# A change to a kernel

A Trainium2 kernel in raw Bass. Each change is traced through the code before it is run; then its result is given, and at the end why.

## The inputs

From the reference program:

~~~python
D_MODEL = 2048
BATCH = 1
SEQ = 256
DEPTH = 2
N_EVEN = (DEPTH + 1) // 2
N_ODD = DEPTH // 2
RMS_EPS = 1e-6
HG_HEADS = 8
HG_KDIM = 128
HG_VDIM = D_MODEL // 2 // HG_HEADS
HG_CHUNK = 64
HG_K_TOTAL = HG_HEADS * HG_KDIM
HG_V_TOTAL = HG_HEADS * HG_VDIM
SB_HEADS = 8
SB_HEAD_DIM = D_MODEL // 2 // SB_HEADS
SB_BLOCK = 128
SB_TOTAL = SB_HEADS * SB_HEAD_DIM
AB_SIZES = (HG_K_TOTAL, HG_K_TOTAL, HG_V_TOTAL, HG_V_TOTAL, SB_TOTAL, SB_TOTAL, SB_TOTAL)
AB_IN_DIM = sum(AB_SIZES)
AB_SPLITS = tuple(int(v) for v in np.cumsum(AB_SIZES)[:-1])
MIX_WIDTH = HG_V_TOTAL + SB_TOTAL
POOL_WINDOWS = (2, 4, 8, 16)
N_POOL_GROUPS = len(POOL_WINDOWS)
POOL_GROUP = D_MODEL // N_POOL_GROUPS
FFN_HIDDEN = -(-8 * D_MODEL // (3 * 256)) * 256
kernel_name = 'hgrn2_stickbreak_pool_hybrid'
_drawn_inputs = setup_inputs
def setup_inputs(seed: int = 0) -> dict:
    key = jax.random.key(seed)
    ks = jax.random.split(key, 14)
    f32 = jnp.float32
    nrm = lambda k, shape, fan_in: jax.random.normal(k, shape, f32) * (fan_in ** -0.5)
    return {
        'x': jax.random.normal(ks[0], (BATCH, SEQ, D_MODEL), f32),
        'mix_norm': 1.0 + 0.02 * jax.random.normal(ks[1], (DEPTH, D_MODEL), f32),
        'ffn_norm': 1.0 + 0.02 * jax.random.normal(ks[2], (DEPTH, D_MODEL), f32),
        'final_norm': 1.0 + 0.02 * jax.random.normal(ks[3], (D_MODEL,), f32),
        'ab_w_in': nrm(ks[4], (N_EVEN, D_MODEL, AB_IN_DIM), D_MODEL),
        'lb_logits': 0.1 * jax.random.normal(ks[5], (N_EVEN + 1, HG_K_TOTAL), f32),
        'hg_out_norm': 1.0 + 0.02 * jax.random.normal(ks[6], (N_EVEN, HG_VDIM), f32),
        'ab_w_out': nrm(ks[7], (N_EVEN, MIX_WIDTH, D_MODEL), MIX_WIDTH),
        'pool_w': nrm(ks[8], (N_ODD, N_POOL_GROUPS, POOL_GROUP, POOL_GROUP), POOL_GROUP),
        'pool_scale': 1.0 + 0.02 * jax.random.normal(ks[9], (N_ODD, D_MODEL), f32),
        'ffn_w_gate': nrm(ks[10], (DEPTH, D_MODEL, FFN_HIDDEN), D_MODEL),
        'ffn_w_up': nrm(ks[11], (DEPTH, D_MODEL, FFN_HIDDEN), D_MODEL),
        'ffn_w_down': nrm(ks[12], (DEPTH, FFN_HIDDEN, D_MODEL), FFN_HIDDEN),
    }
def setup_inputs(seed=0):
    import zlib
    import numpy as np
    out = dict(_drawn_inputs(seed))
    spreads = {}
    factors = {'mix_norm': 2.741,
     'ffn_norm': 3.272,
     'final_norm': 2.939,
     'lb_logits': 8.0,
     'hg_out_norm': 6.301,
     'pool_scale': 4.78}
    for name, (base, spread) in spreads.items():
        noise = np.random.default_rng([zlib.crc32(name.encode()), seed]).standard_normal(out[name].shape)
        drawn = base * np.exp(spread * noise) if base else spread * noise
        out[name] = __import__('jax').numpy.asarray(drawn.astype(out[name].dtype))
    for name, factor in factors.items():
        out[name] = (out[name] * factor).astype(out[name].dtype)
    return out
~~~

## The kernel

This version passes the check below. Parts that the changes do not touch are left out, as marked.

~~~python
from contextlib import ExitStack, contextmanager
from dataclasses import dataclass
import concourse.bass as bass
from concourse import mybir
F32 = mybir.dt.float32
F32R = mybir.dt.float32r
U32 = mybir.dt.uint32
ALU = mybir.AluOpType
ACT = mybir.ActivationFunctionType
AX = mybir.AxisListType
P = 128
TOKENS = 256
D = 2048
DT = D // P
FFN = 5632
HEADS = 8
PAIRS = HEADS // 2
EPS = 1e-6
RING = 4
AHEAD = 3
COLS = 256
# ... lines 22 to 28 stand in the diff
SPILL = 16
HG_LINKS = 30
LEVELS = 7
S_V, J_V = (0, 12), (0, 5)
S_QK, J_QK = (4, 8, 16, 20), (1, 3, 6, 8)
HG_SLOTS, HG_JOBS = 8, 4
S_HG, J_HG = 24, 10
X_HG = 2 * PAIRS
S_OUTB, J_OUTB = S_HG + HG_SLOTS * PAIRS, J_HG + HG_JOBS * PAIRS
# ... lines 38 to 45 stand in the diff
SLOTS, JOBS = S_FFN1 + FFN_SLOTS, J_FFN1 + FFN_JOBS
T_OUT, T_H0 = 0, 4
T_POOL = T_H0 + UNIT_ALL
T_MIX = T_POOL + 4
T_H1 = T_MIX + 4
T_HIDDEN = (T_H0, T_H1)
N_MIX0, N_FFN0, N_MIX1, N_FFN1, N_FINAL = range(5)
V_MIX, V_FFN, V_LB, V_HGN, V_ALL = 0, 32, 64, 80, 81
# ... lines 54 to 98 stand in the diff
assert LAYERS[0][-1].down[-1][0] + 1 == S_POOL and LAYERS[1][-1].down[-1][0] + 1 == SLOTS
assert LAYERS[0][-1].j_down + 4 == J_POOL and LAYERS[1][-1].j_down + 4 == JOBS
BLOCK_OF = {k + i: (k, i) for groups in LAYERS for g in groups for k in g.blocks for i in range(BLOCK)}
@dataclass
class Place:
    at: int
    free: int
    lap: int
def places():
    free = [(s % RING, s + 1) for s in range(S_FFN0 - RING, S_FFN0)]
    laps, out, s = [S_FFN0 // RING] * RING, {}, S_FFN0
    def take():
        at, lo = free.pop(0)
# ... lines 112 to 123 left out
PLACES = places()
SOURCE = (0, 0, 2, 0, 1, 3)
def split_at(t):
    return t % RING if t < S_FFN0 else (t - S_FFN0) % AHEAD
# ... lines 128 to 133 left out
class Count:
    def __init__(self, base, stride=0, i=0):
        self.base, self.stride, self.i = base, stride, i
    def __add__(self, k):
        return Count(self.base + k, self.stride, self.i)
    def times(self, k):
        return Count(self.base * k, self.stride * k, self.i)
    def lap(self):
        return Count(self.base // RING, self.stride // RING, self.i)
    @property
    def place(self):
        assert self.stride % RING == 0
        return self.base % RING
    @property
    def parity(self):
        assert self.stride % 2 == 0
        return self.base % 2
    @property
    def value(self):
        return self.base + self.i * self.stride if self.stride else self.base
# ... lines 154 to 159 left out
        self.eng, self.sem, self.base, self.n, self.used = eng, sem, 0, 0, 0
# ... lines 161 to 181 left out
def trunk(nc, x, mix_norm, ffn_norm, final_norm, ab_w_in, lb_logits, hg_out_norm, ab_w_out,
          pool_w, pool_scale, w_gate, w_up, w_down, out):
    with ExitStack() as ctx:
        def sb(name, shape, dt=F32):
            return ctx.enter_context(nc.sbuf_tensor(name, shape, dt))
        def sem(name):
            return ctx.enter_context(nc.semaphore(name))
# ... lines 189 to 191 left out
        hi = sb("hi", [P, RING, SLOT], F32R)
        lo = sb("lo", [P, RING, SLOT], F32R)
        xn = sb("xn", [P, 2, D])
        act = sb("act", [P, DT, 2, TOKENS], F32R)
        mid = sb("mid", [P, DT, 2, TOKENS], F32R)
# ... lines 197 to 204 left out
        norms = sb("norms", [P, 5, 2])
# ... lines 206 to 214 left out
        def pair(a):
# ... lines 216 to 234 left out
        g_of = work[:, 0:2048].rearrange("p (u h d) -> p u h d", u=2, h=2)
# ... lines 236 to 248 left out
        main = ctx.enter_context(nc.psum_tensor("main", [P, 4, 512], F32))
# ... lines 250 to 254 left out
        bank_a, bank_b = main[:, 0:2, :], main[:, 2:4, :]
# ... lines 256 to 262 left out
        hi_ready = sem("hi_ready")
# ... lines 264 to 281 left out
        lo_ready = sem("lo_ready")
        job_emptied = sem("job_emptied")
        row_rstd = sem("row_rstd")
# ... lines 285 to 292 left out
        level_kept = sem("level_kept")
        f_ready = sem("f_ready")
        hg_o = sem("hg_o")
        hg_out = sem("hg_out")
# ... lines 297 to 302 stand in the diff
        w_T = sem("w_T")
        sb_pv = sem("sb_pv")
        z_done = sem("z_done")
        level_done = sem("level_done")
# ... lines 307 to 314 left out
        turned = sem("turned")
        turn_hi = sem("turn_hi")
        turn_taken = sem("turn_taken")
# ... lines 318 to 324 left out
        a_ready = sem("a_ready")
        up_kept = sem("up_kept")
# ... lines 327 to 339 left out
        def _(sp):
# ... lines 341 to 344 left out
            def load(s, src, depth):
# ... lines 346 to 348 left out
                sp.dma_start(dst, src).then_inc(raw_loaded[s.place], 16)
            def block_rows(w, row, depth, col):
                return w[row:row + depth * P, bass.ds(col, COLS)].rearrange("(k p) c -> p k c", p=P)
            def wide_rows(w, row, col, depth=4):
                return w[row:row + depth * P, col:col + WIDE].rearrange("(k p) c -> p k c", p=P)
# ... lines 354 to 358 left out
            sp.dma_start(first_half(0), wide_rows(ab_w_in[0], 0, VB, 2)).then_inc(raw_first, 16)
            load_x(1)
            sp.dma_start(first_half(1), wide_rows(ab_w_in[0], 2 * P, VB, 2)).then_inc(raw_loaded[0], 16)
# ... lines 362 to 374 left out
            with sp.Fori(1, PAIRS + 1) as p:
                for n, part in enumerate((FA, QA, IA, GA)):
# ... lines 377 to 379 left out
            for s0, row in ((S_OUTB, 1024), (S_OUTA, 0)):
                for m in range(4):
                    for i in range(2):
                        load(Count(s0 + 2 * m + i), wide_rows(ab_w_out[0], row + WIDE * i, WIDE * m), 4)
            def place(p, src):
                sp.wait_ge(lo_ready, p.free)
# ... lines 386 to 392 stand in the diff
            for layer, groups in enumerate(LAYERS):
# ... lines 394 to 413 stand in the diff
                            else:
                                sp.dma_start(across, final_norm.partition_broadcast(P)).then_inc(final_loaded, 16)
            for h in range(2):
                for n, (a, b) in enumerate(((0, 3 * WIDE), (3 * WIDE, D))):
                    sp.wait_ge(out_scaled[2 * h + n], 1)
                    sp.dma_start(out[0, h * P:(h + 1) * P, a:b], xn[:, h, a:b]).then_inc(out_stored, 16)
            sp.wait_ge(out_stored, 4 * 16)
        @block.gpsimd
        def _(pool):
# ... lines 423 to 452 left out
            pool.wait_ge(job_emptied, LAYERS[0][-1].j_down)
            pool.wait_ge(slot_used, LAYERS[0][-1].x + 2)
# ... lines 455 to 479 left out
        def _(sc):
# ... lines 481 to 486 left out
            def prepare(t):
                if t in BLOCK_OF:
                    s0, i = BLOCK_OF[t]
                    p = PLACES[s0][SOURCE[i]]
                    if i in SUM_FOR:
                        sc.wait_ge(sum_made, BLOCK_SUMS * block_index(s0) + SUM_FOR[i])
                    else:
                        sc.wait_ge(raw_loaded[p.at], 16 * p.lap)
                else:
                    p = PLACES[t][0]
                    sc.wait_ge(raw_loaded[p.at], 16 * p.lap)
                sc.wait_ge(slot_used, split_free(t))
                copy(hi[:, split_at(t), :], raw[:, p.at, :]).then_inc(hi_ready, 1)
# ... lines 500 to 612 left out
            def take_hi(k, dst, gain):
                sc.wait_ge(turned, k + 1)
# ... lines 615 to 621 left out
            def take_hidden(layer, u, u_local):
                take_hi(T_HIDDEN[layer] + u, mid[:, 4 * u_local:4 * u_local + 4, 0, :], None)
            def take_x(k, m, gain):
                take_hi(k, act[:, 4 * m:4 * m + 4, 0, :], gain + 4 * m)
# ... lines 626 to 630 left out
            def row_root(norm):
                sc.wait_ge(row_sum, norm)
                root(norms[:, norm, :], norms[:, norm, :], 1.0 / D).then_inc(row_rms, 1)
            def keep_x(k, m, gain, layer):
                sc.wait_ge(turned, k + 1)
# ... lines 636 to 652 left out
            for j in range(8):
# ... lines 654 to 657 left out
                if j % 2:
                    sc.wait_ge(job_emptied, J_OUTA + j // 2 + 1)
                    square(N_FFN0, j // 2)
                elif j > 0:
                    keep_x(T_OUT + j // 2 - 1, j // 2 - 1, V_FFN, 0)
            def squash(out_, in_, norm, h, used):
                need(sc, sig_used, used)
                sigmoid(out_, in_, norms[:, norm, h:h + 1]).then_inc(gate_sig, 1)
            def unit_out(s, bank_, norm, used):
                sc.wait_ge(slot_used, s + 1)
                for h in range(2):
# ... lines 669 to 677 stand in the diff
                    if b == 0:
                        row_root(N_FFN0)
                        keep_x(T_OUT + 3, 3, V_FFN, 0)
                else:
                    if b == 0:
                        keep_x(T_MIX + 2, 2, V_FFN + DT, 1)
                        sc.wait_ge(x_mixed, GROUPS)
                        square(N_FFN1, GROUPS - 1)
                    if b == 1:
                        keep_x(T_MIX + 3, 3, V_FFN + DT, 1)
                        row_root(N_FFN1)
                if b == 2:
                    sums_hi(layer, 0)
                if b == 4:
                    sums_hi(layer, 1)
            for layer, groups in enumerate(LAYERS):
                norm = (N_FFN0, N_FFN1)[layer]
                if layer == 1:
                    for g in range(GROUPS):
                        prepare(S_POOL + g + AHEAD)
                        if g == 0:
                            row_root(N_MIX1)
                            take_x(T_POOL + 3, 3, V_MIX + DT)
                        else:
                            if g > 1:
# ... lines 703 to 718 stand in the diff
                                sc.wait_ge(slot_used, s + 1)
                                copy(c11, bank_x).then_inc(p1_kept, 1)
                            prepare(s + AHEAD)
                        for i in range(2):
                            prepare(g.x + i + AHEAD)
                        for b in range(4):
                            s = g.ups[1] + b
                            if b == 0:
                                sc.wait_ge(gate_ready, 4 * g.pair + 1)
                                squash(sig[:, 0, :], c11, norm, 0, used)
                            if b == 1:
                                sc.wait_ge(gate_ready, 4 * g.pair + 2)
                                squash(sig[:, 0, :], sig[:, 1, :], norm, 1, used + 1)
                            if b == 2:
                                for h in range(2):
                                    sc.wait_ge(gate_ready, 4 * g.pair + 3 + h)
# ... lines 735 to 762 stand in the diff
            sc.wait_ge(row_rstd, N_FINAL + 1)
            sc.wait_ge(x_gained, 3)
            nc.scalar.mul(xn[:, 1, 0:3 * WIDE], xn[:, 1, 0:3 * WIDE],
                          norms[:, N_FINAL, 1:2]).then_inc(out_scaled[2], 1)
        @block.vector
        def _(ve):
            V = nc.vector
            chain = Chain(ve, dve_chain)
            def mul(out_, a, b):
                return V.tensor_tensor(out_, a, b, ALU.mult)
            def split(s):
                need(ve, hi_ready, s + 1)
                V.tensor_tensor(lo[:, s.place, :], raw[:, s.place, :], hi[:, s.place, :].bitcast(F32),
                                ALU.subtract).then_inc(lo_ready, 1)
            def prepare(t):
                ve.wait_ge(hi_ready, t + 1)
                s0, i = BLOCK_OF.get(t, (t, 0))
                at = [p.at for p in PLACES[s0]]
                src = raw[:, at[SOURCE[i]], :]
                V.tensor_tensor(lo[:, split_at(t), :], src, hi[:, split_at(t), :].bitcast(F32), ALU.subtract
                                ).then_inc(lo_ready, 1)
                if t not in BLOCK_OF:
                    return
                def add(a, b):
                    V.tensor_tensor(raw[:, at[a], :], raw[:, at[a], :], raw[:, at[b], :], ALU.add
                                    ).then_inc(sum_made, 1)
                def loaded(n):
                    ve.wait_ge(raw_loaded[at[n]], 16 * PLACES[s0][n].lap)
                if i == 0:
                    loaded(1)
                    add(0, 1)
                    loaded(2)
                    add(1, 2)
                if i == 1:
                    add(0, 2)
                if i == 2:
                    loaded(3)
                    ve.wait_ge(sum_made, BLOCK_SUMS * block_index(s0) + 3)
                    add(3, 0)
            def empty(out_, s, job, crosses):
                need(ve, cross_ready, crosses + 1)
                V.tensor_tensor(out_, bank(job)[:, :, 0:TOKENS], cross, ALU.add).then_inc(job_emptied, 1)
            def divide(a, job):
                need(ve, job_emptied, job + 1)
                mul(a, a, rstd2).then_inc(divided, 1)
            def add_residual(s, bank_, m):
                need(ve, slot_used, s + 1)
                xs = xn[:, :, WIDE * m:WIDE * (m + 1)]
                V.tensor_tensor(xs, xs, bank_, ALU.add).then_inc(job_emptied, 1)
# ... lines 812 to 1027 left out
            def take_hidden(layer, u, u_local):
                take_lo(T_HIDDEN[layer] + u, mid[:, 4 * u_local:4 * u_local + 4, :, :], None)
            def take_x(k, m, gain):
                take_lo(k, act[:, 4 * m:4 * m + 4, :, :], gain + 4 * m)
# ... lines 1032 to 1065 left out
            def gate_out(layer, u, slot_of, norm, k):
                ve.wait_ge(turned, k)
                for h in range(2):
                    ve.wait_ge(gate_sig, 2 * (UNIT_ALL * layer + u) + h + 1)
                    ins = scaled(g_of[:, slot_of, h, :], bank_a[:, h, :], norm, h, sig[:, h, :])
                    if h == 0:
                        chain.link(ins)
                ins.then_inc(job_emptied, 1)
            def up_out(s, slot_of, norm):
                need(ve, slot_used, s + 1)
                chain.settle()
                for h in range(2):
                    ins = scaled(g_of[:, slot_of, h, :], bank_b[:, h, :], norm, h, g_of[:, slot_of, h, :])
                    if h == 0:
                        chain.link(ins)
                ins.then_inc(job_emptied, 1)
            def keep_z(g):
# ... lines 1083 to 1091 left out
                ins.then_inc(job_emptied, 1)
            def mix_in(g):
                ve.wait_ge(mix_done, g + 1)
                xs = xn[:, :, WIDE * g:WIDE * (g + 1)]
                V.tensor_tensor(xs, xs, aux[:, 0:2, :], ALU.add).then_inc(x_mixed, 1)
# ... lines 1097 to 1104 left out
            ve.wait_ge(job_emptied, J_OUTA)
# ... lines 1106 to 1114 left out
            def start_of_layer(layer, b, norm):
                if layer == 0:
                    if b == 0:
                        sum_rows(norm)
                        keep_x(T_OUT + 3, 3, 0)
                        invert(norm)
                else:
                    if b == 0:
                        keep_x(T_MIX + 2, 2, 1)
                        mix_in(GROUPS - 1)
                    if b == 1:
                        keep_x(T_MIX + 3, 3, 1)
                        sum_rows(norm)
                        invert(norm)
                if b == 1:
                    sums_of(layer, 0)
                if b == 2:
                    sums_lo(layer, 0)
                if b == 3:
                    sums_of(layer, 1)
                if b == 4:
                    sums_lo(layer, 1)
            for layer, groups in enumerate(LAYERS):
                norm = (N_FFN0, N_FFN1)[layer]
                if layer == 1:
                    ve.wait_ge(scale_loaded, 16)
                    for g in range(GROUPS):
                        if g > 0:
                            keep_z(g)
                            prepare(S_POOL + g + AHEAD)
                            if g > 1:
                                keep_x(T_MIX + g - 2, g - 2, 1)
                            mix_in(g - 1)
                        else:
                            sum_rows(N_MIX1)
                            invert(N_MIX1)
                            ve.wait_ge(row_rstd, N_MIX1 + 1)
# ... lines 1152 to 1165 stand in the diff
                        ve.wait_ge(p1_kept, g.pair + 1)
                        ve.wait_ge(slot_used, g.x + 1)
                        chain.link(V.tensor_tensor(e, bank_q6, c11, ALU.subtract))
                        prepare(g.x + 1 + AHEAD)
                        chain.settle()
                        chain.link(V.tensor_tensor(g_of[:, 1, 0, :], bank_q5, e, ALU.add))
                        chain.link(V.tensor_tensor(e, e, bank_p7, ALU.subtract))
                        for b in range(4):
                            s = g.ups[1] + b
                            if b == 0:
                                ve.wait_ge(slot_used, g.x + 2)
                                V.tensor_tensor(c11, bank_x, c11, ALU.add).then_inc(gate_ready, 1)
                                chain.settle()
                                V.tensor_tensor(c21, bank_q4, e, ALU.subtract).then_inc(gate_ready, 1)
                                V.tensor_tensor(g_of[:, 1, 0, :], g_of[:, 1, 0, :], bank_q3, ALU.add).then_inc(gate_ready, 1)
                                V.tensor_tensor(e, bank_q5, e, ALU.add).then_inc(gate_ready, 1)
                                ve.wait_ge(gate_sig, u0 + 1)
                                scaled(sig[:, 0, :], c11, norm, 0, sig[:, 0, :]).then_inc(gates_out, 1)
                                ve.wait_ge(up_kept, g.pair + 1)
                                ve.wait_ge(gates_out, g.pair + 1)
                                mul(g_of[:, 0, 0, :], g_of[:, 0, 0, :], sig[:, 0, :]).then_inc(sig_used, 1)
                            if b == 1:
                                ve.wait_ge(gate_sig, u0 + 2)
                                chain.link(scaled(c21, c21, norm, 1, sig[:, 0, :]))
                                chain.settle()
                                mul(g_of[:, 0, 1, :], g_of[:, 0, 1, :], c21).then_inc(sig_used, 1)
                            if b == 2:
                                for h in range(2):
                                    ve.wait_ge(gate_sig, u0 + 3 + h)
                                    ins = scaled(g_of[:, 1, h, :], g_of[:, 1, h, :], norm, h, sig[:, h, :])
                                    if h == 0:
                                        chain.link(ins)
                                ins.then_inc(sig_used, 1)
                            if b == 3:
                                ve.wait_ge(sig_used, 3 * g.pair + 3)
# ... lines 1201 to 1233 stand in the diff
                                xs = xn[:, h, WIDE * (m - 1):WIDE * m]
                                ins = mul(xs, xs, across[:, WIDE * (m - 1):WIDE * m])
                                if h == 0:
                                    chain.link(ins)
# ... lines 1238 to 1240 left out
            ve.wait_ge(row_rstd, N_FINAL + 1)
# ... lines 1242 to 1245 left out
            ve.wait_ge(job_emptied, JOBS)
            for h in range(2):
                xs = xn[:, h, 3 * WIDE:]
# ... lines 1249 to 1251 left out
        def _(pe):
            mm = nc.tensor.matmul
            def slot(s, job, rhs, k0, depth, first, last):
# ... lines 1255 to 1257 left out
                for c in range(2):
                    for n in range(depth):
                        at = n * COLS + c * P
# ... lines 1261 to 1264 left out
                ins.then_inc(slot_used, 1)
# ... lines 1266 to 1302 left out
            def wide(s, o2, lhs, k0, first, last):
                pe.wait_ge(hi_ready, s + 1)
                at = split_at(s)
                for c in range(2):
                    for h in range(2):
                        for n in range(4):
                            w_hi = hi[:, at, n * WIDE:(n + 1) * WIDE]
                            mm(o2[:, h, :], lhs[:, k0 + n, c, h * P:(h + 1) * P], w_hi,
                               start=(first and c == 0 and n == 0), stop=False)
                pe.wait_ge(lo_ready, s + 1)
                for h in range(2):
                    for n in range(4):
                        w_lo = lo[:, at, n * WIDE:(n + 1) * WIDE]
                        ins = mm(o2[:, h, :], lhs[:, k0 + n, 0, h * P:(h + 1) * P], w_lo, start=False,
                                 stop=(last and n == 3))
                ins.then_inc(slot_used, 1)
# ... lines 1319 to 1322 left out
            def product(s, o, a, first, last):
                pe.wait_ge(hi_ready, s + 1)
                at = split_at(s)
# ... lines 1326 to 1334 left out
            def wide_tiles(s, job, lhs, k0, tiles):
                at = split_at(s)
                for n in tiles:
                    w_hi, w_lo = (a[:, at, n * WIDE:(n + 1) * WIDE] for a in (hi, lo))
                    for h in range(2):
                        o = bank(Count(job))[:, h, :]
                        t_hi, t_lo = (lhs[:, k0 + n, c, h * P:(h + 1) * P] for c in range(2))
# ... lines 1342 to 1345 left out
            def natural(s, job, k0, first, last):
# ... lines 1347 to 1349 left out
                for n in range(DEPTH):
                    w_hi, w_lo = (a[:, s.place, n * COLS:(n + 1) * COLS] for a in (hi, lo))
                    for h in range(2):
                        o = bank(job)[:, h, 0:COLS]
                        t_hi, t_lo = (act[:, k0 + n, c, h * P:(h + 1) * P] for c in range(2))
# ... lines 1355 to 1462 left out
            def turn_wide(k, src):
                need(pe, turn_taken, k)
                for d in range(4):
                    for h in range(2):
                        at = (d % 2) * TOKENS + h * P
                        ins = turn(aux[:, 2 + d // 2, at:at + P], src[:, h, d * P:(d + 1) * P])
                ins.then_inc(turned, 1)
            def turn_hidden(layer, u, slot_of):
                turn_wide(T_HIDDEN[layer] + u, g_of[:, slot_of])
            def turn_xn(k, m):
                turn_wide(k, xn[:, :, WIDE * m:WIDE * (m + 1)])
            def mix(g):
                if g == 0:
                    pe.wait_ge(windows_made, 2 * GROUPS)
                pe.wait_ge(job_emptied, J_POOL + g + 1)
# ... lines 1478 to 1481 left out
                mm(aux[:, 1, :], window[:, g, P:2 * P], Z[:, 0, :], start=False, stop=True).then_inc(mix_done, 1)
# ... lines 1483 to 1486 left out
            for j in range(8):
                wide_job(S_OUTA + j, J_OUTA + j // 2, mid, 4 * (j % 2), j % 2 == 0, j % 2 == 1)
                if j % 2 == 0 and j > 0:
                    pe.wait_ge(job_emptied, J_OUTA + j // 2)
                    turn_xn(T_OUT + j // 2 - 1, j // 2 - 1)
            def a_tiles(r, h):
                return [act[:, 4 * r:4 * r + 4, c, h * P:(h + 1) * P] for c in range(2)]
            def sum_tiles(k, u, h):
                return [sums[k][c][:, u, :, h, :] for c in range(2)]
            def gate_block(g, k):
                s, start, end = g.blocks[k], k == 0, k == 1
# ... lines 1498 to 1503 stand in the diff
            def start_of_layer(layer, b):
                if layer == 0 and b == 0:
                    pe.wait_ge(job_emptied, J_FFN0)
                    turn_xn(T_OUT + 3, 3)
                if layer == 1 and b == 0:
                    pe.wait_ge(x_mixed, GROUPS - 1)
                    turn_xn(T_MIX + 2, 2)
                    mix(GROUPS - 1)
                if layer == 1 and b == 1:
                    pe.wait_ge(x_mixed, GROUPS)
                    turn_xn(T_MIX + 3, 3)
            for layer, groups in enumerate(LAYERS):
                if layer == 1:
                    for g in range(GROUPS):
                        pe.wait_ge(turn_taken, T_POOL + g + 1)
                        pe.wait_ge(job_emptied, J_POOL + g - 1)
                        wide(S_POOL + g, (bank_a, bank_b)[g % 2], act, 4 * g, True, True)
                        if g == 0:
                            pe.wait_ge(job_emptied, J_POOL)
                            turn_xn(T_POOL + 3, 3)
                        if g > 1:
                            pe.wait_ge(x_mixed, g - 1)
# ... lines 1526 to 1540 stand in the diff
                            if r == 0:
# ... lines 1542 to 1575 stand in the diff
    import numpy as np
    from concourse import bacc
    from concourse.bass_utils import run_bass_kernel_spmd
    nc = bacc.Bacc("TRN2", target_bir_lowering=False, num_devices=1)
# ... lines 1580 to 1587 left out
~~~

## The check

Each version is built for the chip and then run in the instruction-level simulator with its race detector on. The run must end, and the outputs must be finite and agree with the reference within bounds. A version can fail by a data race, a semaphore race, a deadlock, NaN or inf, wrong values, a read of memory that it has not written, or a refusal by the build. The simulator fills memory that was never written with NaN and refuses most reads of bytes that still belong to an earlier tile.

## Change 1, to the kernel above

~~~diff
--- before.py
+++ after.py
@@ -22,7 +22,7 @@
 DEPTH = 8
 SLOT = DEPTH * COLS
 QA, FA, IA, GA, QB, KB, VB = (1024 * n for n in range(7))
-UNITS = (2, 2, 2, 2, 3)
+UNITS = (3, 2, 2, 2, 2)
 WIDE = 512
 WINDOWS = (2, 4, 8, 16)
 GROUPS = len(WINDOWS)
@@ -38,8 +38,8 @@
 S_OUTA, J_OUTA = S_OUTB + 8, J_OUTB + 4
 UNIT_ALL = sum(UNITS)
 BLOCK, BLOCK_SUMS = 6, 4
-FFN_SLOTS = 12 * UNIT_ALL + 6 * (len(UNITS) - 1)
-FFN_JOBS = 2 * UNIT_ALL + 4 * len(UNITS) - 3 * (len(UNITS) - 1)
+FFN_SLOTS = 12 * UNIT_ALL + 6 * len(UNITS)
+FFN_JOBS = 6 + 5 * len(UNITS)
 S_FFN0, J_FFN0 = S_OUTA + 8, J_OUTA + 4
 S_POOL, J_POOL = S_FFN0 + FFN_SLOTS, J_FFN0 + FFN_JOBS
 S_FFN1, J_FFN1 = S_POOL + GROUPS, J_POOL + GROUPS
@@ -54,45 +54,43 @@
 @dataclass
 class Group:
     layer: int
-    unit: int
-    n: int
-    pair: int = 0
+    a: int
+    pair: int
     blocks: tuple = ()
     x: int = 0
     ups: tuple = ()
     j_up: int = 0
-    plain: tuple = ()
+    slot: int = 0
+    job: int = 0
+    early: tuple = ()
     down: tuple = ()
     j_down: int = 0
     @property
     def first(self):
-        return self.unit == 0
+        return self.a == 1
     @property
     def final(self):
-        return self.unit + self.n == UNIT_ALL
-@dataclass
-class Plain:
-    unit: int
-    local: int
-    slot: int
-    job: int
+        return self.a + 2 == UNIT_ALL
+PAIR_DOWN = ((0, 0), (1, 0), (0, 1), (1, 1), (2, 0), (2, 1), (3, 0), (3, 1))
+AFTER = {4: 0, 5: 1, 6: 2}
 def ffn_groups(s, j, layer):
     out, u = [], 0
     for index, n in enumerate(UNITS):
-        g = Group(layer, u, n, (len(UNITS) - 1) * layer + index - 1)
-        alone = range(n) if g.first else range(2, n)
-        if not g.first:
+        g = Group(layer, u + n - 2, len(UNITS) * layer + index)
+        if g.first:
+            g.slot, g.job = s, j
+            up_a = s + 8
+            k0 = up_a + 4 + 2
+            k1 = k0 + BLOCK + 2
+            g.early = (up_a + 4, up_a + 5, k0 + BLOCK, k0 + BLOCK + 1)
+            j += 6
+        else:
             k0, up_a, k1 = s, s + BLOCK, s + BLOCK + 4
-            g.blocks, g.x = (k0, k1), k1 + BLOCK
-            g.ups, g.j_up = (up_a, g.x + 2), j
-            s, j = g.x + 6, j + 1
-        g.plain = tuple(Plain(u + i, i, s + 8 * k, j + 2 * k) for k, i in enumerate(alone))
-        s, j = s + 8 * len(alone), j + 2 * len(alone)
-        order = [(m, i) for m in range(4) for i in range(n)]
-        if n == 2:
-            order[1], order[2] = order[2], order[1]
-        g.down, g.j_down = tuple((s + k, m, i) for k, (m, i) in enumerate(order)), j
-        s, j, u = s + 4 * n, j + 4, u + n
+        g.blocks, g.x = (k0, k1), k1 + BLOCK
+        g.ups, g.j_up = (up_a, g.x + 2), j
+        s, j = g.x + 6, j + 1
+        g.down, g.j_down = tuple((s + k, m, i) for k, (m, i) in enumerate(PAIR_DOWN)), j
+        s, j, u = s + 8, j + 4, u + n
         out.append(g)
     return out
 LAYERS = (ffn_groups(S_FFN0, J_FFN0, 0), ffn_groups(S_FFN1, J_FFN1, 1))
@@ -297,6 +295,8 @@
         q_ready = sem("q_ready")
         g_ready = sem("g_ready")
         windows_made = sem("windows_made")
+        half_used = sem("half_used")
+        half_added = sem("half_added")
         mix_done = sem("mix_done")
         slot_used = sem("slot_used")
         x_T = sem("x_T")
@@ -386,7 +386,7 @@
                 sp.dma_start(raw[:, p.at, :].rearrange("p (k c) -> p k c", k=4), src).then_inc(raw_loaded[p.at], 16)
             def gate_block(layer, g, k):
                 for p, (row, u) in zip(PLACES[g.blocks[k]], ((0, 0), (0, 1), (1, 1), (1, 0))):
-                    place(p, wide_rows(w_gate[layer], WIDE * (2 * k + row), WIDE * (g.unit + u)))
+                    place(p, wide_rows(w_gate[layer], WIDE * (2 * k + row), WIDE * (g.a + u)))
             def unit(w, s, u):
                 for k in range(4):
                     place(PLACES[s + k][0], wide_rows(w, WIDE * k, WIDE * u))
@@ -394,20 +394,28 @@
                 if layer == 1:
                     for g in range(GROUPS):
                         place(PLACES[S_POOL + g][0], pool_w[0, g].rearrange("(k p) c -> p k c", p=P))
+                def early_down(g, m):
+                    place(PLACES[g.early[m]][0], wide_rows(w_down[layer], WIDE * (g.a - 1), WIDE * m))
                 for g in groups:
-                    if g.blocks:
+                    if g.first:
+                        unit(w_gate[layer], g.slot, g.a - 1)
+                        unit(w_up[layer], g.slot + 4, g.a - 1)
+                        unit(w_up[layer], g.ups[0], g.a)
+                        early_down(g, 0)
+                        early_down(g, 1)
                         gate_block(layer, g, 0)
-                        unit(w_up[layer], g.ups[0], g.unit)
-                        gate_block(layer, g, 1)
-                        for k in range(2):
-                            place(PLACES[g.x + k][0], wide_rows(w_gate[layer], WIDE * (2 * k + 1), WIDE * g.unit))
-                        unit(w_up[layer], g.ups[1], g.unit + 1)
-                    for u in g.plain:
-                        unit(w_gate[layer], u.slot, u.unit)
-                        unit(w_up[layer], u.slot + 4, u.unit)
+                        early_down(g, 2)
+                        early_down(g, 3)
+                    else:
+                        gate_block(layer, g, 0)
+                        unit(w_up[layer], g.ups[0], g.a)
+                    gate_block(layer, g, 1)
+                    for k in range(2):
+                        place(PLACES[g.x + k][0], wide_rows(w_gate[layer], WIDE * (2 * k + 1), WIDE * g.a))
+                    unit(w_up[layer], g.ups[1], g.a + 1)
                     for s, m, i in g.down:
-                        place(PLACES[s][0], wide_rows(w_down[layer], WIDE * (g.unit + i), WIDE * m))
-                        if g.final and m == 0 and i == g.n - 1:
+                        place(PLACES[s][0], wide_rows(w_down[layer], WIDE * (g.a + i), WIDE * m))
+                        if g.final and m == 0 and i == 1:
                             sp.wait_ge(slot_used, g.x + 2)
                             if layer == 0:
                                 sp.dma_start(across, pool_scale[0].partition_broadcast(P)).then_inc(scale_loaded, 16)
@@ -669,9 +677,10 @@
                     squash(sig[:, h, :], bank_[:, h, :], norm, h, used)
             def keep_up(s, g, norm):
                 sc.wait_ge(slot_used, s + 1)
-                sc.wait_ge(turned, T_HIDDEN[g.layer] + g.unit)
+                sc.wait_ge(turned, T_HIDDEN[g.layer] + g.a)
+                bank_ = bank_a if g.first else bank_b
                 for h in range(2):
-                    ins = nc.scalar.mul(g_of[:, 0, h, :], bank_b[:, h, :], norms[:, norm, h:h + 1])
+                    ins = nc.scalar.mul(g_of[:, 0, h, :], bank_[:, h, :], norms[:, norm, h:h + 1])
                 ins.then_inc(up_kept, 1)
             def start_of_layer(layer, b):
                 if layer == 0:
@@ -703,16 +712,36 @@
                                 keep_x(T_MIX + g - 2, g - 2, V_FFN + DT, 1)
                             sc.wait_ge(x_mixed, g)
                             square(N_FFN1, g - 1)
+                def up_a(g):
+                    for b in range(4):
+                        s = g.ups[0] + b
+                        if b == 3:
+                            keep_up(s, g, norm)
+                        prepare(s + AHEAD)
+                        if g.first and b == 1:
+                            take_hidden(layer, g.a - 1, 0)
                 for g in groups:
                     used = 3 * g.pair
+                    if g.first:
+                        for b in range(8):
+                            s = g.slot + b
+                            if b == 3:
+                                sc.wait_ge(row_rstd, 2 * layer + 2)
+                                sc.wait_ge(a_ready, 2 * layer + 1)
+                                unit_out(s, bank_a, norm, used)
+                            prepare(s + AHEAD)
+                            start_of_layer(layer, b)
+                        up_a(g)
+                        for m in range(2):
+                            prepare(g.early[m] + AHEAD)
+                    for i in range(BLOCK):
+                        prepare(g.blocks[0] + i + AHEAD)
+                    if g.first:
+                        for m in range(2, 4):
+                            prepare(g.early[m] + AHEAD)
+                    else:
+                        up_a(g)
                     if g.blocks:
-                        for i in range(BLOCK):
-                            prepare(g.blocks[0] + i + AHEAD)
-                        for b in range(4):
-                            s = g.ups[0] + b
-                            if b == 3:
-                                keep_up(s, g, norm)
-                            prepare(s + AHEAD)
                         for i in range(BLOCK):
                             s = g.blocks[1] + i
                             if i == 0:
@@ -735,28 +764,15 @@
                                     squash(sig[:, h, :], g_of[:, 1, h, :], norm, h, used + 2)
                             prepare(s + AHEAD)
                             if b == 2:
-                                take_hidden(layer, g.unit, 0)
-                    for u in g.plain:
-                        for b in range(8):
-                            s = u.slot + b
-                            if b == 3:
-                                if g.first and u.local == 0:
-                                    sc.wait_ge(row_rstd, 2 * layer + 2)
-                                    sc.wait_ge(a_ready, 2 * layer + 1)
-                                unit_out(s, bank_a, norm, 0 if g.first else used + 3)
-                            prepare(s + AHEAD)
-                            if b == 0 and u.local > 0:
-                                take_hidden(layer, u.unit - 1, u.local - 1)
-                            if g.first and u.local == 0:
-                                start_of_layer(layer, b)
+                                take_hidden(layer, g.a, 0)
                     for n, (s, m, i) in enumerate(g.down):
                         if s + AHEAD < SLOTS:
                             prepare(s + AHEAD)
                         if n == 0:
-                            take_hidden(layer, g.unit + g.n - 1, g.n - 1)
-                        if g.final and layer == 0 and m > 0 and i == 0:
-                            take_x(T_POOL + m - 1, m - 1, V_MIX + DT)
-                        if g.final and i == g.n - 1:
+                            take_hidden(layer, g.a + 1, 1)
+                        if g.final and layer == 0 and n in AFTER:
+                            take_x(T_POOL + AFTER[n], AFTER[n], V_MIX + DT)
+                        if g.final and i == 1:
                             sc.wait_ge(job_emptied, g.j_down + m + 1)
                             square((N_MIX1, N_FINAL)[layer], m)
             row_root(N_FINAL)
@@ -1152,14 +1168,47 @@
                             keep_z(g)
                             prepare(S_POOL + g + AHEAD)
                             take_x(T_POOL + 3, 3, V_MIX + DT)
+                def up_a(g):
+                    for b in range(4):
+                        prepare(g.ups[0] + b + AHEAD)
+                        if g.first and b == 1:
+                            take_hidden(layer, g.a - 1, 0)
+                def early_down(g, m):
+                    xs = xn[:, :, WIDE * m:WIDE * (m + 1)]
+                    if m < 2:
+                        add_residual(Count(g.early[m]), (bank_b, bank_a)[m], m)
+                        return
+                    for h in range(2):
+                        ve.wait_ge(half_used, 4 * layer + 2 * (m - 2) + h + 1)
+                        V.tensor_tensor(xs[:, h], xs[:, h], bank_b[:, h, :], ALU.add
+                                        ).then_inc(half_added if h == 0 else job_emptied, 1)
                 for g in groups:
                     c21, e = sig[:, 1, :], g_of[:, 1, 1, :]
-                    u0 = 2 * (UNIT_ALL * layer + g.unit)
+                    u0 = 2 * (UNIT_ALL * layer + g.a)
+                    if g.first:
+                        for b in range(8):
+                            s = g.slot + b
+                            if b == 3:
+                                ve.wait_ge(row_rstd, norm + 1)
+                                gate_out(layer, g.a - 1, 1, norm, T_HIDDEN[layer])
+                            if b == 7:
+                                ve.wait_ge(job_emptied, g.job + 1)
+                                up_out(s, 1, norm)
+                            prepare(s + AHEAD)
+                            start_of_layer(layer, b, norm)
+                        up_a(g)
+                        for m in range(2):
+                            early_down(g, m)
+                            prepare(g.early[m] + AHEAD)
+                    for i in range(BLOCK):
+                        prepare(g.blocks[0] + i + AHEAD)
+                    if g.first:
+                        for m in range(2, 4):
+                            early_down(g, m)
+                            prepare(g.early[m] + AHEAD)
+                    else:
+                        up_a(g)
                     if g.blocks:
-                        for i in range(BLOCK):
-                            prepare(g.blocks[0] + i + AHEAD)
-                        for b in range(4):
-                            prepare(g.ups[0] + b + AHEAD)
                         for i in range(BLOCK):
                             prepare(g.blocks[1] + i + AHEAD)
                         prepare(g.x + AHEAD)
@@ -1201,33 +1250,18 @@
                                 up_out(s, 1, norm)
                             prepare(s + AHEAD)
                             if b == 2:
-                                take_hidden(layer, g.unit, 0)
-                    for u in g.plain:
-                        slot_of = u.local % 2
-                        for b in range(8):
-                            s = u.slot + b
-                            if b == 3:
-                                if g.first and u.local == 0:
-                                    ve.wait_ge(row_rstd, norm + 1)
-                                gate_out(layer, u.unit, slot_of, norm, T_HIDDEN[layer] + max(0, u.unit - 1))
-                            if b == 7:
-                                ve.wait_ge(job_emptied, u.job + 1)
-                                up_out(s, slot_of, norm)
-                            prepare(s + AHEAD)
-                            if b == 0 and u.local > 0:
-                                take_hidden(layer, u.unit - 1, u.local - 1)
-                            if g.first and u.local == 0:
-                                start_of_layer(layer, b, norm)
+                                take_hidden(layer, g.a, 0)
                     for n, (s, m, i) in enumerate(g.down):
-                        if i == g.n - 1:
+                        if i == 1:
                             add_residual(Count(s), (bank_a, bank_b)[m % 2], m)
                         if s + AHEAD < SLOTS:
                             prepare(s + AHEAD)
                         if n == 0:
-                            take_hidden(layer, g.unit + g.n - 1, g.n - 1)
-                        if g.final and layer == 0 and m > 0 and i == 0:
-                            take_x(T_POOL + m - 1, m - 1, V_MIX + DT)
-                        if g.final and layer == 1 and m > 0 and i == 0:
+                            take_hidden(layer, g.a + 1, 1)
+                        if g.final and layer == 0 and n in AFTER:
+                            take_x(T_POOL + AFTER[n], AFTER[n], V_MIX + DT)
+                        if g.final and layer == 1 and n in AFTER:
+                            m = AFTER[n] + 1
                             ve.wait_ge(final_loaded, 16)
                             ve.wait_ge(sq_done, 8 * (N_FINAL - 1) + 2 * m)
                             for h in range(2):
@@ -1498,6 +1532,8 @@
                 product(s, bank_x, a_tiles(2 * k, 0), start, end)
                 product(s + 1, bank_q5, sum_tiles(k, 1, 1), start, end)
                 product(s + 2, bank_q3, sum_tiles(k, 1, 0), start, end)
+                if k == 0 and g.first:
+                    pe.wait_ge(job_emptied, g.job + 4)
                 product(s + 3, bank_q6, sum_tiles(k, 0, 0), start, end)
                 product(s + 4, bank_p7, sum_tiles(k, 0, 1), start, end)
                 product(s + 5, bank_q4, a_tiles(2 * k + 1, 1), start, end)
@@ -1526,15 +1562,55 @@
                             turn_xn(T_MIX + g - 2, g - 2)
                         if g > 0:
                             mix(g - 1)
+                def up_a(g, bank_):
+                    for b in range(4):
+                        wide(g.ups[0] + b, bank_, act, 4 * b, b == 0, b == 3)
+                        if g.first and b == 1:
+                            pe.wait_ge(job_emptied, g.job + 2)
+                            turn_hidden(layer, g.a - 1, 1)
+                def early_half(s, m, h):
+                    if m == 3:
+                        pe.wait_ge(half_added if h == 0 else job_emptied, 2 * layer + 1 if h == 0 else g.job + 5)
+                    at = split_at(s)
+                    for n in range(4):
+                        w_hi, w_lo = (a[:, at, n * WIDE:(n + 1) * WIDE] for a in (hi, lo))
+                        t_hi, t_lo = (mid[:, n, c, h * P:(h + 1) * P] for c in range(2))
+                        mm(bank_b[:, h, :], t_hi, w_hi, start=(n == 0), stop=False)
+                        mm(bank_b[:, h, :], t_lo, w_hi, start=False, stop=False)
+                        ins = mm(bank_b[:, h, :], t_hi, w_lo, start=False, stop=(n == 3))
+                    ins.then_inc(half_used, 1)
                 for g in groups:
+                    if g.first:
+                        for b in range(8):
+                            if b < 4:
+                                pe.wait_ge(turn_taken, (T_OUT, T_MIX)[layer] + b + 1)
+                            if b % 4 == 0:
+                                pe.wait_ge(job_emptied, g.job + b // 4 - 1)
+                            wide(g.slot + b, (bank_a, bank_b)[b // 4], act, 4 * (b % 4), b % 4 == 0, b % 4 == 3)
+                            start_of_layer(layer, b)
+                        pe.wait_ge(job_emptied, g.job + 1)
+                        up_a(g, bank_a)
+                        pe.wait_ge(turn_taken, T_HIDDEN[layer] + 1)
+                        wide(g.early[0], bank_b, mid, 0, True, True)
+                        pe.wait_ge(up_kept, g.pair + 1)
+                        wide(g.early[1], bank_a, mid, 0, True, True)
                     if g.blocks:
-                        pe.wait_ge(job_emptied, g.j_up - 1)
+                        pe.wait_ge(job_emptied, g.job + 3 if g.first else g.j_up - 1)
                         need(pe, gates_out, g.pair)
                         pe.wait_ge(a_ready, 2 * layer + 1)
                         gate_block(g, 0)
-                        pe.wait_ge(job_emptied, g.j_up)
-                        for b in range(4):
-                            wide(g.ups[0] + b, bank_b, act, 4 * b, b == 0, b == 3)
+                        if g.first:
+                            for m in (2, 3):
+                                s = g.early[m]
+                                pe.wait_ge(hi_ready, s + 1)
+                                pe.wait_ge(lo_ready, s + 1)
+                                early_half(s, m, 0)
+                                early_half(s, m, 1)
+                                pe.sem_inc(slot_used, 1)
+                            pe.wait_ge(job_emptied, g.j_up - 1)
+                        else:
+                            pe.wait_ge(job_emptied, g.j_up)
+                            up_a(g, bank_b)
                         pe.wait_ge(a_ready, 2 * layer + 2)
                         gate_block(g, 1)
                         for r in range(2):
@@ -1542,34 +1618,23 @@
                                 pe.wait_ge(p1_kept, g.pair + 1)
                             product(g.x + r, bank_x, a_tiles(2 * r + 1, 0), r == 0, r == 1)
                         pe.wait_ge(up_kept, g.pair + 1)
+                        pe.wait_ge(job_emptied, g.j_up)
                         for b in range(4):
                             wide(g.ups[1] + b, bank_b, act, 4 * b, b == 0, b == 3)
                             if b == 2:
                                 pe.wait_ge(sig_used, 3 * g.pair + 2)
-                                turn_hidden(layer, g.unit, 0)
-                    for u in g.plain:
-                        for b in range(8):
-                            if g.first and u.local == 0 and b < 4:
-                                pe.wait_ge(turn_taken, (T_OUT, T_MIX)[layer] + b + 1)
-                            if b % 4 == 0:
-                                pe.wait_ge(job_emptied, u.job + b // 4 - 1)
-                            wide(u.slot + b, (bank_a, bank_b)[b // 4], act, 4 * (b % 4), b % 4 == 0, b % 4 == 3)
-                            if b == 0 and u.local > 0:
-                                pe.wait_ge(job_emptied, u.job)
-                                turn_hidden(layer, u.unit - 1, (u.local - 1) % 2)
-                            if g.first and u.local == 0:
-                                start_of_layer(layer, b)
+                                turn_hidden(layer, g.a, 0)
                     for n, (s, m, i) in enumerate(g.down):
-                        pe.wait_ge(turn_taken, T_HIDDEN[layer] + g.unit + i + 1)
+                        pe.wait_ge(turn_taken, T_HIDDEN[layer] + g.a + i + 1)
                         if i == 0:
                             pe.wait_ge(job_emptied, g.j_down + m - 1)
-                        wide(s, (bank_a, bank_b)[m % 2], mid, 4 * i, i == 0, i == g.n - 1)
+                        wide(s, (bank_a, bank_b)[m % 2], mid, 4 * i, i == 0, i == 1)
                         if n == 0:
                             pe.wait_ge(job_emptied, g.j_down)
-                            turn_hidden(layer, g.unit + g.n - 1, (g.n - 1) % 2)
-                        if g.final and layer == 0 and m > 0 and i == 0:
-                            pe.wait_ge(job_emptied, g.j_down + m)
-                            turn_xn(T_POOL + m - 1, m - 1)
+                            turn_hidden(layer, g.a + 1, 1)
+                        if g.final and layer == 0 and n in AFTER:
+                            pe.wait_ge(job_emptied, g.j_down + AFTER[n] + 1)
+                            turn_xn(T_POOL + AFTER[n], AFTER[n])
 _INS = ["x", "mix_norm", "ffn_norm", "final_norm", "ab_w_in", "lb_logits", "hg_out_norm", "ab_w_out",
         "pool_w", "pool_scale", "ffn_w_gate", "ffn_w_up", "ffn_w_down"]
 def kernel(**inputs):
~~~

### Trace

1. The hunks in order.
- `UNITS` becomes (3,2,2,2,2).
- `FFN_SLOTS` and `FFN_JOBS` get new formulas.
- `Group` and `ffn_groups` are rebuilt: the first group holds one lone unit plus a pair, with four `early` down slots.
- Semaphores `half_used` and `half_added` are added.
- SP load order: lone gate and up, pair up, `early` 0 and 1, gate block 0, `early` 2 and 3, gate block 1.
- ScalarE: `keep_up` reads `bank_a` in a first group; the order of `prepare`, `take_hidden` and `take_x` changes.
- VectorE: `early_down` adds into `xn`; the lone unit uses `g_of` slot 1.
- TensorE: a `job_emptied` wait inside `gate_block`, `early_half`, `pe.sem_inc(slot_used, 1)`, and `AFTER` for the turns.

2. Slot and job counts. First group from s: lone s..s+7, `ups[0]` s+8..11, `early` s+12 and s+13, k0 s+14..19, `early` s+20 and s+21, k1 s+22..27, x s+28 and s+29, `ups[1]` s+30..33, down s+34..41. That is 42. Each later group takes 22+8=30. 42+4*30=162, and `12 * 11 + 6 * 5` = 162. Jobs: 6+1+4=11, then 5 each, 31 in all; `6 + 5 * 5` = 31. Both asserts hold.

3. Do the engines prepare consecutive slots? ScalarE ends `up_a` at t=s+14, then `early` gives s+15 and s+16, block 0 gives s+17..22, `early` 2 and 3 give s+23 and s+24, block 1 starts at s+25. VectorE runs the same list, and SP loads in slot order. The bodies of `places` and `block_index` are left out, so their handling of the new spacing cannot be checked.

4. Pair counters. `pair` runs 0..4 and 5..9. For the layer-0 first group, gate squashes for unit 0 give `gate_sig` 1 and 2; `u0 = 2*(0+1) = 2`, so the pair waits 3..6. Layer 1 starts at 22. `used = 3 * g.pair` is 0 and 15, which matches three `sig_used` per pair over five pairs. These agree.

5. Lone unit to `mid`. PE turns slot 1 after `pe.wait_ge(job_emptied, g.job + 2)`, which `up_out` raises. `keep_up` waits `turned` at T_HIDDEN+1 before writing slot 0, so it waits for a turn that PE issues after `ups[0]+1`. ScalarE has prepared `ups[0]+4` by then, and at b=2 prepares `ups[0]+5`, which is `early[1]`. No cycle. The later write of `mid[0:4]` for unit `g.a` waits for a PE turn issued after the early matmuls; the Trainium skill (TensorE page) states that matmuls complete in program order, so those reads are over.

6. Could the lone unit's new slot 1 meet the staging of `sums_of`, which runs at b=3 after `gate_out`? Its body is left out, so nothing can be settled there.

7. Banks for `early` 0 and 1. `early[0]` writes `bank_b` after job g.job+2 emptied it. `early[1]` writes `bank_a` after `up_kept` at pair+1, so ScalarE's read is done. Gate block 0 starts after g.job+3, and `bank_q6` after g.job+4. The definitions of the product banks are left out. The non-first order writes `ups[0]` to `bank_b` between the two halves of the gate accumulation, so the six product banks should lie outside `bank_b`. Early 2 and 3 in `bank_b` then do not touch them.

8. Half counters. In layer 0, `half_used` reaches 1,2 for m=2 and 3,4 for m=3; VectorE waits `4*0+2*(m-2)+h+1` = 1,2,3,4. In layer 1 it waits 5..8. `half_added` gives two per layer; PE waits 1 then 3. For m=3, h=1 waits g.job+5, raised after m=2's second half was read. `half_used` is attached to the last matmul of each half, so the PSUM handover is a true completion signal. `ups[1]` writes `bank_b` only after `g.j_up` = g.job+6. All closes.

9. Early residual and other uses of `xn`. `add_residual` on `early[0]` follows the row statistics: `gate_out` waits `row_rstd`, which follows the squares, and the last turns of `xn` precede on PE. This order holds.

10. Down tail. Layer 0 final, n=4: PE waits j_down+1 and turns m=0; n=5 waits j_down+2; n=6 waits j_down+3. VectorE adds m=2 at n=5 before its own `take_x(T_POOL + 1)`. Layer 1 waits `sq_done` 26, 28, 30 at n=4,5,6; ScalarE has squared m=0,1,2 by n=2,3,5. No cycle.

11. Now `slot_used` for `early` 2 and 3. Everywhere printed besides, the increment is `ins.then_inc(slot_used, 1)` on the last matmul. Here the last matmul's increment goes to `half_used`, and the code then issues
`early_half(s, m, 1)` and `pe.sem_inc(slot_used, 1)`.
Is that increment ordered behind the matmuls? The Trainium skill (PSUM page) separates engine instructions from sequencer-only ones such as semaphore operations: the sequencer waits only for dispatch of earlier instructions, so a trailing increment can fire while the matmul is in flight. No wait stands between the second half and `sem_inc`.

12. Who relies on it? ScalarE's `prepare(early[2] + 3)` runs `sc.wait_ge(slot_used, split_free(t))` and then `copy(hi[:, split_at(t), :], ...)`. With `(t - S_FFN0) % AHEAD` and AHEAD=3, t=s+23 and the early slot s+20 share one `hi` place. While the last matmuls of s+20 still read `hi` and `lo` there, the count can already stand at s+21. `half_used` is waited on by VectorE only, so it does not hold ScalarE's copy. VectorE's own write to `lo` comes after its `half_used` waits for that slot, so `lo` is covered; `hi` is not.

13. Is there another edge? `raw_loaded` or `sum_made` in `prepare` concerns the source. For t=s+23, index 1 of block k1, the source is a raw load or a sum; a sum could come through VectorE, but `SUM_FOR` is left out. For index 1 the source is raw 0, and VectorE's sum for it is made at index 0, t=s+22, before `early_down(g, 2)`. That gives no order against the half matmuls. For m=3, t=s+24 has the same form.

14. The same increment can also arrive before the attached increment of the product at k0+5, so a wait at that level could be met by the wrong one. That is a semaphore race of the same cause.

15. Weighing. The counts, banks and turns close. The open fault is the detached `slot_used` increment in the first group of layer 0, which leaves ScalarE's overwrite of `hi` unordered with the last early matmuls. The printed uses of `chain.settle` suggest that issue order on one engine is not taken as completion. The likely report is a data race on `hi`, with a semaphore race next; a pass remains possible if the simulator completes matmuls before running the detached increment.

Verdict before the run: it fails with a data race (chance of passing: 42 in 100).

### Result

The version failed with a semaphore race.

~~~text
SemaphoreRace: PE (I-7354) increments semaphore 155:slot_used from 92 to 93 and is not ordered after Activation (I-1396)'s wait for it >= 91, which can be met by PE (I-7313) (incremented it to 91) and also by this update: on hardware the wait may pass after either.
~~~

## Trying a fix

Steps 11 and 14 found this. With S_FFN0 = 72, `early[2]` is slot 92, whose detached `pe.sem_inc(slot_used, 1)` makes 92 to 93. It can precede slot 90's product increment, which makes 91, so Activation's wait for 91 is ambiguous. The last matmul must carry it.

~~~diff
--- before.py
+++ after.py
@@ -1180,5 +1180,8 @@
                         return
                     for h in range(2):
-                        ve.wait_ge(half_used, 4 * layer + 2 * (m - 2) + h + 1)
+                        if h == 0:
+                            ve.wait_ge(half_used, 2 * layer + m - 1)
+                        else:
+                            ve.wait_ge(slot_used, g.early[m] + 1)
                         V.tensor_tensor(xs[:, h], xs[:, h], bank_b[:, h, :], ALU.add
                                         ).then_inc(half_added if h == 0 else job_emptied, 1)
@@ -1579,5 +1582,5 @@
                         mm(bank_b[:, h, :], t_lo, w_hi, start=False, stop=False)
                         ins = mm(bank_b[:, h, :], t_hi, w_lo, start=False, stop=(n == 3))
-                    ins.then_inc(half_used, 1)
+                    ins.then_inc(half_used if h == 0 else slot_used, 1)
                 for g in groups:
                     if g.first:
@@ -1607,5 +1610,4 @@
                                 early_half(s, m, 0)
                                 early_half(s, m, 1)
-                                pe.sem_inc(slot_used, 1)
                             pe.wait_ge(job_emptied, g.j_up - 1)
                         else:
~~~

The last matmul of half 1 now raises `slot_used`, so the count follows every read of `hi` and `lo`. VectorE waits `half_used` 1, 2, then 3, 4 for first halves, and `slot_used` at `early[m] + 1` for second halves; no wait cycle appears. The main risk is a hidden second fault, such as the left-out staging of `sums_of` meeting slot 1 of `g_of`, or the left-out product bank definitions. A pass is more likely than not. Chance of passing: 73 in 100.

The patched version passed the check.

The run bears out the patch: the reported semaphore race is absent and the outputs agree, though the patched version was not run on a chip. The patch cures the fault. It keeps the early down slots and the handover by halves; `half_used` now counts first halves alone, and the second half is announced by `slot_used`. The same `early_half` serves layer 1, so no further place needs mending. The left-out staging of `sums_of` and the product bank definitions stay unread; the pass reports no fault in them.

## Why change 1 failed

The Trainium skill's PSUM page gives the rule: a sequencer instruction waits only for dispatch of earlier matmuls, while an increment on a matmul fires at its completion. Before the change every printed `slot_used` increment sat on a last matmul, and matmuls complete in program order, so the counts arrived in slot order. A chip is exposed to harm by the detached one: `hi` could be overwritten while matmuls read it.

The trace in hindsight. Steps 11 and 14 reached the cause; step 15 ranked it wrongly, putting "a data race on `hi`" first and "a semaphore race next". Step 12 looked at `early[2] + 3`, slot 95, whose wait is for 93. An increment that may come early can also serve lower waits, and ScalarE reaches `prepare(93)`, which likely holds the reported wait, before that. Asking which earlier `slot_used` waits the increment follows neither directly nor through the increments they count would have shown the ambiguous count.

Step 14 named the level of "the product at k0+5", which is 92; the reported wait is one level lower, at the product at k0+4.

Step 12 holds in that `lo` is covered for the early slots' own data. Slot 90's data is another matter: VectorE's `prepare(93)` comes before `early_down(g, 2)` and waits for `hi_ready`, so a premature pass by ScalarE exposes slot 90's `lo` as well.

Step 15's possible pass leaned on the order of one simulated run; the detector judges the orders that hardware allows. Step 15 also placed the fault in "the first group of layer 0" alone; the first group of layer 1 runs the same `sem_inc`, and the patched version removes it for both.

To carry over. When a change moves the increment of a counting semaphore from the engine instruction that ends the work, here the last matmul, to a standalone `sem_inc`, check every wait at or below its new value. For a wait below that value, where the increment is ordered after neither the wait nor the increments that the wait counts, the count itself becomes ambiguous, besides the data of the slot it announces.
